# A change to a kernel

A Trainium2 kernel in raw Bass. Each change is traced through the code before it is run; then its result is given, and at the end why.

## The inputs

From the reference program:

~~~python
D_MODEL = 1024
BATCH = 1
SEQ = 256
DEPTH = 2
DEC_BATCH = 8
DEC_SEQ = 1
PAST_LEN = 2048
PAGE_SIZE = 128
D_MIX = D_MODEL
W_A = D_MIX // 2
RG_BLOCKS = 8
RG_BW = W_A // RG_BLOCKS
CONV_W = 4
RG_C = 8.0
W_B = D_MIX - W_A
HG_HEADS = 4
HG_DK = W_B // HG_HEADS
HG_DV = W_B // HG_HEADS
HK = HG_HEADS * HG_DK
HG_CHUNK = 64
D_IN = 2 * W_A + 2 * HK + 2 * W_B
D_FF = ((8 * D_MODEL // 3 + 255) // 256) * 256
N_EXPERTS = 8
TOP_K = 2
N_DENSE = (DEPTH + 1) // 2
N_MOE = DEPTH // 2
EPS = 1e-6
kernel_name = "hymba_style_rglru_hgrn2_moe_adaln_decode"
F32 = jnp.float32
_drawn_inputs = setup_inputs
def setup_inputs(seed: int = 0) -> dict:
    key = jax.random.key(seed)
    ks = iter(jax.random.split(key, 40))
    def nrm(shape, scale=1.0):
        return jax.random.normal(next(ks), shape, F32) * scale
    u = jax.random.uniform(next(ks), (DEPTH, W_A), F32, minval=0.9, maxval=0.999)
    s = u ** (1.0 / RG_C)
    rg_lambda = jnp.log(s) - jnp.log1p(-s)
    return {
        "x_prompt": nrm((BATCH, SEQ, D_MODEL)),
        "x_sample": nrm((DEC_BATCH, DEC_SEQ, D_MODEL)),
        "c_prompt": nrm((BATCH, D_MODEL)),
        "c_sample": nrm((DEC_BATCH, D_MODEL)),
        "state_rglru_h": nrm((DEPTH, DEC_BATCH, W_A)),
        "state_rglru_conv": nrm((DEPTH, DEC_BATCH, CONV_W - 1, W_A)),
        "state_hgrn": nrm((DEPTH, DEC_BATCH, HG_HEADS, HG_DK, HG_DV), 0.5),
        "mod_w": nrm((DEPTH, D_MODEL, 6 * D_MODEL), 0.5 * D_MODEL ** -0.5),
        "mod_b": nrm((DEPTH, 6 * D_MODEL), 0.02),
        "norm1_g": 1.0 + nrm((DEPTH, D_MODEL), 0.02),
        "norm2_g": 1.0 + nrm((DEPTH, D_MODEL), 0.02),
        "w_in": nrm((DEPTH, D_MODEL, D_IN), D_MODEL ** -0.5),
        "conv_w": nrm((DEPTH, CONV_W, W_A), CONV_W ** -0.5),
        "conv_b": nrm((DEPTH, W_A), 0.02),
        "rg_wa": nrm((DEPTH, RG_BLOCKS, RG_BW, RG_BW), RG_BW ** -0.5),
        "rg_ba": nrm((DEPTH, W_A), 0.02),
        "rg_wx": nrm((DEPTH, RG_BLOCKS, RG_BW, RG_BW), RG_BW ** -0.5),
        "rg_bx": nrm((DEPTH, W_A), 0.02),
        "rg_lambda": rg_lambda,
        "rg_out_g": 1.0 + nrm((DEPTH, W_A), 0.02),
        "hg_lb_logits": nrm((DEPTH, HK), 0.1),
        "hg_norm_g": 1.0 + nrm((DEPTH, W_B), 0.02),
        "w_out": nrm((DEPTH, D_MIX, D_MODEL), D_MIX ** -0.5),
        "ffn_w1": nrm((N_DENSE, D_MODEL, D_FF), D_MODEL ** -0.5),
        "ffn_w3": nrm((N_DENSE, D_MODEL, D_FF), D_MODEL ** -0.5),
        "ffn_w2": nrm((N_DENSE, D_FF, D_MODEL), D_FF ** -0.5),
        "router_w": nrm((N_MOE, D_MODEL, N_EXPERTS), D_MODEL ** -0.5),
        "moe_w1": nrm((N_MOE, N_EXPERTS, D_MODEL, D_FF), D_MODEL ** -0.5),
        "moe_w3": nrm((N_MOE, N_EXPERTS, D_MODEL, D_FF), D_MODEL ** -0.5),
        "moe_w2": nrm((N_MOE, N_EXPERTS, D_FF, D_MODEL), D_FF ** -0.5),
        "final_g": 1.0 + nrm((D_MODEL,), 0.02),
    }
def setup_inputs(seed=0):
    import zlib
    import numpy as np
    out = dict(_drawn_inputs(seed))
    spreads = {}
    factors = {'norm1_g': 2.754,
     'norm2_g': 4.389,
     'rg_ba': 8.0,
     'rg_bx': 6.847,
     'rg_out_g': 23.43,
     'hg_norm_g': 8.0,
     'final_g': 7.749}
    for name, (base, spread) in spreads.items():
        noise = np.random.default_rng([zlib.crc32(name.encode()), seed]).standard_normal(out[name].shape)
        drawn = base * np.exp(spread * noise) if base else spread * noise
        out[name] = __import__('jax').numpy.asarray(drawn.astype(out[name].dtype))
    for name, factor in factors.items():
        out[name] = (out[name] * factor).astype(out[name].dtype)
    return out
~~~

## The kernel

This version passes the check below. Parts that the changes do not touch are left out, as marked.

~~~python
import concourse.bass as bass
from concourse import mybir
from contextlib import ExitStack
D = 1024
T = 256
NS = 8
N = T + NS
P = 128
KC = D // P
L = 2
WA = 512
AC = WA // P
H = 4
U = 3072 // P
F = 2816
FC = F // P
NE = 8
CW = 4
EPS = 1e-6
COND = 1 + NS
LOT = 128
MAXLOTS = NE + 2 * N // (LOT + 1)
G = F // 256
R = 9
SLAB = 2048
LEVELS = 8
def trunk(nc, a, o):
# ... lines 28 to 30 left out
    ALU = mybir.AluOpType
    ACT = mybir.ActivationFunctionType
    AX = mybir.AxisListType
    ctx = ExitStack()
    with ctx:
        def sb(name, shape, dt=fp32):
            return ctx.enter_context(nc.sbuf_tensor(name, shape, dt))
        def sem(name):
            return ctx.enter_context(nc.semaphore(name))
        ring = sb("ring", [P, R, SLAB])
        xT = sb("xT", [P, KC, N])
        hT = sb("hT", [P, KC, N])
        par = sb("par", [P, 5 * P])
        modT = sb("modT", [P, L, 6 * KC, COND])
        uT = sb("uT", [P, U * N])
        mixed = nc.sbuf_base
        yT = sb("yT", [P, KC, N])
        AT = sb("AT", [P, 2, H, P])
        ATx = sb("ATx", [P, H, P])
        vtok = sb("vtok", [P, 2, H, P])
        S = sb("S", [P, NS * H, P])
        oT = sb("oT", [P, H, N])
        bT = sb("bT", [P, H, T])
        xaP = sb("xaP", [P, AC, CW - 1 + T])
        gw = sb("gw", [P, 2, AC, P])
        mixed_end = nc.sbuf_base
        short = nc.sbuf_base
        ar = sb("ar", [P, 7 * H * N])
# ... lines 59 to 62 left out
        before = sb("before", [P, P])
# ... lines 64 to 79 left out
        f32r = mybir.dt.float32r
        def split_at(name, n, offset, words):
            return [[nc.alloc_sbuf_tensor_at(f"{name}_{part}{i}", [P, words], f32r,
                                             offset=offset + 4 * words * (2 * i + x))
                     for i in range(n)] for x, part in enumerate(("hi", "lo"))]
        assert 6 * 4 * SLAB <= mixed_end - mixed
        wH, wL = split_at("slab", 3, mixed, SLAB)
        (hH,), (hL,) = split_at("tokens", 1, short + 4 * 4608, 1024)
        aH, aL = split_at("act", 2, short, 256)
        ps = [ctx.enter_context(nc.psum_tensor(f"ps{i}", [P, 512], fp32)) for i in range(8)]
        u = uT[:, :].rearrange("p (c n) -> p c n", n=N)
        XA, GA, QB, FB, IB, GB = (u[:, 4 * i:4 * i + 4, :] for i in range(6))
        prow = uT[:, 0:5 * P].rearrange("p (t c) -> p t c", c=P)
        xrow = uT[:, 1024:1024 + 3 * D].rearrange("p (t c) -> p t c", c=D)
        modrow = hT[0:COND, :, :].rearrange("p c n -> p (c n)")[:, 0:512].rearrange("p (i n) -> p i n", i=2)
        yrow = xrow
        act = uT[:, 0:FC * N].rearrange("p (c n) -> p c n", n=N)
        h2tok = uT[:, 0:3 * D].rearrange("p (t c) -> p t c", c=D)
        acc = uT[:, 3 * D:3 * D + KC * N].rearrange("p (c n) -> p c n", n=N)
        rt = uT[:, 5184:5184 + 24 * 3 * NE].rearrange("p (n t e) -> p n t e", t=3, e=NE)
        W4 = H * N
        def lot(i):
            return ar[:, i * W4:(i + 1) * W4].rearrange("p (h n) -> p h n", n=N)
        xc, rg, ig, ag, mu, gt, g2 = (lot(i) for i in range(7))
        LD = [ar[:, 1024 * i:1024 * (i + 1)] for i in range(2)]
        LW = [ar[:, 2048 + 1024 * i:3072 + 1024 * i] for i in range(2)]
# ... lines 106 to 113 left out
        gat = ar[:, 3456:3840].rearrange("p (t j) -> p t j", j=LOT)
        gatT = ar[:, 3840:3840 + N]
        stmp = ar[:, 4224:4608].rearrange("p (t j) -> p t j", j=LOT)
        fsg = [ar[:, 4608 + N * i:4608 + N * (i + 1)] for i in range(2)]
        sfin = ar[:, 5120:5632]
        MODB, G1, G2 = 0, 96, 112
        CWW, CB, BA, BX, LAM, OG, LBL, HG, FG, CP = 128, 160, 168, 176, 184, 192, 200, 208, 216, 224
        CS, SH, SCV = 256, 320, 384
        class Stream:
            def __init__(self):
                self.pos = self.n = 0
                self.loads = [0] * R
                self.user = [None] * R
            def take(self):
                s = self.pos % R
                before_, self.user[s] = self.user[s], self.n
                self.pos += 1
                self.n += 1
                self.loads[s] += 1
                return s, self.loads[s], before_
            def align(self):
                self.pos += -self.pos % R
        IT = 4 * R
        LS = 3 * G
        def mod_rows(n):
            return ps[0 if n < MOD_DONE[0] and n % 2 else 7][0:COND, 0:256]
        def mod_columns(n, count=1):
            o_ = 2 * COND * (n - max(x for x in (0,) + MOD_DONE if x <= n))
            return ps[6][:, o_:o_ + 2 * COND * count].rearrange("p (c b) -> p c b", b=COND)
        full = [sem(f"slot_full{i}") for i in range(R)]
        used = sem("slab_used")
# ... lines 145 to 148 left out
        s_S = sem("sample_state_loaded")
# ... lines 150 to 163 left out
        s_h = sem("h_ready")
# ... lines 165 to 201 left out
        s_osp = sem("o_sample_psum")
# ... lines 203 to 209 left out
        s_oc = sem("vector_outputs")
        s_ocp = sem("vector_outputs_transposed")
        s_or = sem("vector_output_rows")
        s_fp = sem("ffn_up_psum")
        s_fs = sem("ffn_silu")
        s_fa = sem("ffn_act")
        s_fd = sem("ffn_down_psum")
        s_fx = sem("ffn_down_used")
        s_lg = sem("logits_psum")
        s_lgc = sem("logits_used")
# ... lines 220 to 245 left out
        s_ft = sem("final_transposed")
        s_fr = sem("final_rows")
        s_out = sem("outputs_stored")
        c_dve = sem("dve_chain")
        c_lot = sem("choice_step")
        c_act = sem("act_chain")
        c_pool = sem("pool_chain")
        outs = [0]
        class Chain:
            def __init__(self, eng, s, base=0):
                self.eng, self.s, self.n, self.base = eng, s, 0, base
            def __call__(self, ins):
                self.n += 1
                ins.then_inc(self.s, 1)
                self.eng.wait_ge(self.s, self.base + self.n)
        def wide(x, n):
            return x.unsqueeze(len(x.shape)).broadcast_to(list(x.shape) + [n])
        def slots(eng, i):
            def at(t):
                s = t % R
                per = len(range(s, LS, R))
                eng.wait_ge(full[s], i * (16 * per) + 16 * (LOADS[s] + t // R + 1))
                return ring[:, s, :]
            return at
        block = ctx.enter_context(nc.Block())
        @block.sync
        def _(sp):
            st = Stream()
            def load(src, base_used=None):
                s, _, prev = st.take()
                if prev is not None:
                    sp.wait_ge(used, prev + 1)
                w = src.shape[1] * src.shape[2]
                dst = ring[:, s, 0:w].rearrange("p (k n) -> p k n", k=src.shape[1])
                sp.dma_start(dst, src).then_inc(full[s], 16)
            def projections(n0, n1):
                for n in range(n0, n1):
                    l, g = divmod(n, MG)
                    load(a["mod_w"][l].rearrange("(k p) n -> p k n", p=P)[:, :, g * 256:(g + 1) * 256])
# ... lines 285 to 337 left out
        def _(pool):
# ... lines 339 to 352 left out
                      allow_small_or_imprecise_dtypes=True))
            ch(g.iota(ar[:, 0:P].bitcast(i32), pattern=[[1, P]], base=0, channel_multiplier=0))
            ch(g.iota(ar[:, P:2 * P].bitcast(i32), pattern=[[0, P]], base=0, channel_multiplier=1))
            ch(g.memset(AT[:], 0.0))
            g.memset(xaP[:, :, 0:CW - 1], 0.0).then_inc(s_cst, 1)
            for l in range(L):
                pool.wait_ge(s_S, 16 * (l + 1))
                pool.wait_ge(s_f, l + 1)
                fb = FB[:, :, T:N].rearrange("p h b -> p b h")
# ... lines 362 to 366 left out
        def _(pe):
            st = Stream()
            mm = nc.tensor.matmul
            def slab():
                s, n, _ = st.take()
                pe.wait_ge(full[s], 16 * n)
                return ring[:, s, :]
            pe.wait_ge(s_cst, 1)
# ... lines 375 to 390 left out
            def turn_rows():
                n = mods[1]
                pe.wait_ge(s_mev, n + 1)
                if n in MOD_DONE:
                    pe.wait_ge(s_mod, MOD_DONE.index(n) + 1)
                for c in range(2):
                    last = nc.tensor.transpose(mod_columns(n)[:, c, :], modrow[:, n % 2, c * P:(c + 1) * P],
                                               ident[0:COND, 0:COND])
                last.then_inc(s_mtr, 1)
                mods[1] += 1
# ... lines 401 to 415 left out
            def mean_square(n, l):
                pe.wait_ge(s_sq, n)
                for k in range(KC):
                    last = mm(ps[0][:, 0:N], mean[D][:], yT[:, k, :], start=(k == 0), stop=(k == KC - 1))
                last.then_inc(s_ms, 1)
            def layer(l):
# ... lines 422 to 510 left out
                for b in range(NS):
                    for h in range(H):
                        c = h * NS + b
                        last = mm(ps[4][:, c:c + 1], S[:, b * H + h, :], QB[:, h, T + b:T + b + 1],
                                  start=True, stop=True)
                last.then_inc(s_osp, 1)
                project(FILL[l][3])
                pe.wait_ge(s_os, l + 1)
# ... lines 519 to 525 left out
                for g in range(4):
                    w = slab()[:, 0:2048].rearrange("p (k n) -> p k n", k=KC)
                    for m in range(2):
# ... lines 529 to 534 left out
                        if m == 0:
                            last.then_inc(s_wp, 1)
                    last.then_inc(used, 1)
                pe.wait_ge(s_oc, l + 1)
                nc.tensor.transpose(ps[4][0:80, 0:P], outc[:, :], ident[:]).then_inc(s_ocp, 1)
                mean_square(2 * l + 2, l)
                pe.wait_ge(s_h, 2 * l + 2)
            def dense():
                for g in range(G):
                    w1 = slab()[:, 0:2048].rearrange("p (k n) -> p k n", k=KC)
                    w3 = slab()[:, 0:2048].rearrange("p (k n) -> p k n", k=KC)
                    for m in range(2):
                        c = 2 * g + m
                        if c >= 3:
                            pe.wait_ge(s_fa, c - 2)
                        for x, w in enumerate((w1, w3)):
                            for k in range(KC):
                                last = mm(ps[c % 3 * 2 + x][:, 0:N], w[:, k, m * P:(m + 1) * P], hT[:, k, :],
                                          start=(k == 0), stop=(k == KC - 1))
                            if m == 0 and x == 1:
                                last.then_inc(s_fp, 1)
                            elif m == 1:
                                last.then_inc(used, 1)
                pe.wait_ge(s_fa, FC)
                for q in range(4):
                    if q >= 2:
                        pe.wait_ge(s_fx, 2 * q - 2)
                    for i, (k0, k1) in enumerate(DOWN):
                        w = slab()[:, 0:(k1 - k0) * 256].rearrange("p (k n) -> p k n", k=k1 - k0)
                        for m in range(2):
                            for k in range(k0, k1):
                                last = mm(ps[q % 2 * 2 + m][:, 0:N], w[:, k - k0, m * P:(m + 1) * P],
                                          act[:, k, :], start=(k == 0), stop=(k == FC - 1))
                            if i == 2 and m == 0:
                                last.then_inc(s_fd, 1)
                        last.then_inc(used, 1)
            def route():
                rows = (P, P, NS)
                pe.wait_ge(s_rtr, 16)
                for t in range(3):
                    for k in range(KC):
                        last = mm(ps[1][0:rows[t], t * NE:(t + 1) * NE], hT[:, k, t * P:t * P + rows[t]],
                                  rtr[:, k, :], start=(k == 0), stop=(k == KC - 1))
                last.then_inc(s_lg, 1)
                for t in range(3):
                    for q in range(2):
                        n = 2 * t + q
                        if n >= 2:
                            pe.wait_ge(s_htk, n - 1)
                        for c in range(4):
                            last = nc.tensor.transpose(ps[2 + n % 2][0:rows[t], c * P:(c + 1) * P],
                                                       hT[:, 4 * q + c, t * P:t * P + rows[t]], ident[:])
                        last.then_inc(s_htp, 1)
                pe.wait_ge(s_msk, 1)
                m = rt[:, 2]
                for t in range(3):
                    o_ = ps[0][0:rows[t], t * NE:(t + 1) * NE]
                    for s in range(t):
                        mm(o_, ones[:, 0:rows[t]], m[:, s, :], start=(s == 0), stop=False)
                    mm(o_, before[0:rows[t], 0:rows[t]], m[0:rows[t], t, :], start=(t == 0), stop=True)
                for t in range(3):
                    last = mm(ps[0][:, 3 * NE:4 * NE], ones[0:rows[t], :], m[0:rows[t], t, :],
                              start=(t == 0), stop=(t == 2))
                last.then_inc(s_rk, 1)
            def gather(n, q):
                pe.wait_ge(s_sel, n + 1)
                for c in range(4 * q, 4 * q + 4):
                    for t in range(3):
                        last = mm(ps[7][:, c % 4 * P:c % 4 * P + P],
                                  h2tok[0:ROWS[t], t, c * P:(c + 1) * P], sel[0:ROWS[t], t, :],
                                  start=(t == 0), stop=(t == 2))
                last.then_inc(s_gth, 1)
            def turn_gates():
                for t in range(3):
                    last = nc.tensor.transpose(ps[7][:, t * P:t * P + ROWS[t]], gat[0:ROWS[t], t, :],
                                               ident[0:ROWS[t], 0:ROWS[t]])
                last.then_inc(s_gTp, 1)
            def products(out, x, xl, w, wl, start, stop):
                mm(out, x, w, start=start, stop=False)
                mm(out, x, wl, start=False, stop=False)
                return mm(out, xl, w, start=False, stop=stop)
            def moe():
                pe.wait_ge(s_tab, 1)
                lots = pe.value_load(tab[0:1, 0:1], min_val=NE, max_val=MAXLOTS)
# ... lines 619 to 699 left out
        def _(act_):
            A = nc.scalar.activation
            ch = Chain(act_, c_act)
            def rows(name, tile, r0, src, n):
                act_.dma_start(prow[r0:r0 + n, tile, :], src).then_inc(s_row, 16)
            def flat(x, names):
                return x.rearrange(names, p=P)
# ... lines 707 to 729 left out
            def gate_weights(l):
                for x, name in enumerate(("rg_wa", "rg_wx")):
                    for half in range(2):
                        src = a[name][l].rearrange("(c two) i j -> two i c j", two=2)[half]
                        act_.dma_start(gw[64 * half:64 * half + 64, x, :, 64 * half:64 * half + 64], src)\
                            .then_inc(s_gw, 16)
# ... lines 736 to 751 left out
            def mod_row(count):
                for n in range(rowed[0], rowed[0] + count):
                    act_.wait_ge(used, MOD_SLAB[n] + 1)
                    A(modrow[:, n % 2, :], mod_rows(n), ACT.Copy).then_inc(s_mev, 1)
                rowed[0] += count
            mod_row(MOD_DONE[0])
            def rsqrt(out, in_):
                ch(A(out, in_, ACT.Ln, bias=eps[:, 0:1]))
                return A(out, out, ACT.Exp, scale=-0.5)
            def norm(n):
                if n == 0:
                    act_.wait_ge(s_xT, KC)
                else:
                    act_.wait_ge(s_x, n)
                A(yT[:, :, :], xT[:, :, :], ACT.Square).then_inc(s_sq, 1)
            def layer(l):
# ... lines 768 to 834 left out
                ch(A(keT[:, 0], ps[4][:, :].rearrange("p (h e) -> p h e", h=H), ACT.Copy))
                A(keT[:, 1], ps[5][:, :].rearrange("p (h e) -> p h e", h=H), ACT.Copy).then_inc(s_keT, 1)
                act_.wait_ge(s_op, l + 1)
                ch(A(oT[:, 0:2, 0:T], ps[0][:, :].rearrange("p (h t) -> p h t", h=2), ACT.Copy))
# ... lines 839 to 841 left out
                act_.wait_ge(s_kp, l + 1)
                A(sfin, ps[5][:, :], ACT.Copy).then_inc(s_sfs, 1)
                act_.wait_ge(s_sfs, l + 1)
                act_.dma_start(o["new_S_prompt"][l, 0].rearrange("h d e -> d h e"),
                               sfin.rearrange("p (h e) -> p h e", h=H)).then_inc(s_out, 16)
                outs[0] += 1
                mod_row(sum(fill[2]))
                act_.wait_ge(s_osp, l + 1)
                ch(A(oT[:, :, T:N], ps[4][:, 0:H * NS].rearrange("p (h b) -> p h b", h=H), ACT.Copy))
                A(yT[:, AC:, :], oT[:, :, :], ACT.Square).then_inc(s_os, 1)
                mod_row(fill[3])
                act_.wait_ge(s_vbd, NS * (l + 1))
                act_.dma_start(o["new_S_sample"][l].rearrange("b h d e -> d (b h) e"), S[:, :, :])\
                    .then_inc(s_out, 16)
                outs[0] += 1
                act_.wait_ge(s_oms, l + 1)
                for h in range(H):
                    ch(A(LN_OUT(h), ps[h][:, 0:N], ACT.Ln, bias=eps[:, 0:1]))
                A(ar[:, 0:W4], ar[:, 0:W4], ACT.Exp, scale=-0.5).then_inc(s_ors, 1)
                mod_row(fill[4])
                assert rowed[0] == MOD_DONE[l + 1]
                if l + 1 < L:
                    act_.wait_ge(s_out, 16 * outs[0])
                    act_.wait_ge(s_osp, l + 1)
                    act_.dma_start(S[:, :, :], a["state_hgrn"][l + 1].rearrange("b h d e -> d (b h) e"))\
                        .then_inc(s_S, 16)
                    gate_weights(l + 1)
                act_.wait_ge(s_ocp, l + 1)
                A(outr[l][:, :], ps[4][0:80, 0:P], ACT.Copy).then_inc(s_or, 1)
                act_.wait_ge(s_or, l + 1)
                for dst, r0, n_ in (
                        (o["new_h_prompt"][l, 0].rearrange("(c p) -> c p", p=P), 0, 4),
                        (o["new_h_sample"][l].rearrange("b (c p) -> (b c) p", p=P), 4, 32),
                        (o["new_conv_prompt"][l, 0].rearrange("j (c p) -> (j c) p", p=P), 36, 12)):
                    act_.dma_start(dst, outr[l][r0:r0 + n_, :]).then_inc(s_out, 16)
                    outs[0] += 1
                for b in range(NS):
                    act_.dma_start(o["new_conv_sample"][l, b, CW - 2].rearrange("(c p) -> c p", p=P),
                                   outr[l][48 + 4 * b:52 + 4 * b, :]).then_inc(s_out, 16)
                    outs[0] += 1
                norm(2 * l + 1)
                act_.wait_ge(s_ms, 3 * l + 3)
                rsqrt(rs[:, :], ps[0][:, 0:N]).then_inc(s_rs, 1)
            def LN_OUT(h):
                return ar[:, h * N:(h + 1) * N]
            layer(0)
            for c in range(FC):
                if c % 2 == 0:
                    act_.wait_ge(s_fp, c // 2 + 1)
                else:
                    act_.wait_ge(used, FFN + c + 1)
                if c >= 2:
                    act_.wait_ge(s_fa, c - 1)
                A(fsg[c % 2], ps[c % 3 * 2][:, 0:N], ACT.Silu).then_inc(s_fs, 1)
            layer(1)
            rws = (P, P, NS)
            for n in range(6):
                act_.wait_ge(s_htp, n + 1)
                A(h2tok[0:rws[n // 2], n // 2, n % 2 * 512:n % 2 * 512 + 512], ps[2 + n % 2][0:rws[n // 2], :],
                  ACT.Copy).then_inc(s_htk, 1)
            act_.wait_ge(s_red, 1)
            A(rt[:, 20, :, 0], rt[:, 19, :, 0], ACT.Exp).then_inc(s_re, 1)
# ... lines 904 to 906 left out
            def gathered(n, q):
                act_.wait_ge(s_gth, n * 2 + q + 1)
                cp(hgH[:, 4 * q:4 * q + 4, :], ps[7][:, :].rearrange("p (c j) -> p c j", c=4)).then_inc(s_hgH, 1)
            def outputs(n):
                act_.wait_ge(used, n * LS + SLABS)
                for m in range(2):
                    cp(ytok[:, m * 512:(m + 1) * 512], ps[4 + m][:, :]).then_inc(s_yt, 1)
            act_.wait_ge(s_out, 16 * outs[0])
            gathered(0, 0)
            gathered(0, 1)
            with act_.Fori(0, lots) as i:
                slot = slots(act_, i)
                for t in range(LS):
                    w = slot(t)
                    act_.wait_ge(used, i * LS + SLABS + t - 2)
                    cp(wH[t % 3][:, :], w).then_inc(s_hi, 1)
                    if t == 2:
                        outputs(i)
                    if t in FORM_AT:
                        g = FORM_AT[t]
                        act_.wait_ge(used, i * LS + SLABS + LOT_ORDER.index((0, g)) + 1)
                        if g >= 2:
                            act_.wait_ge(s_mua, i * G + g - 1)
# ... lines 930 to 939 left out
            act_.wait_ge(s_x, 2 * L)
            A(yT[:, :, :], xT[:, :, :], ACT.Square).then_inc(s_sq, 1)
            act_.wait_ge(s_ms, 3 * L + 1)
            rsqrt(rs[:, :], ps[0][:, 0:N]).then_inc(s_rs, 1)
# ... lines 944 to 954 left out
        def _(dve):
            V = nc.vector
# ... lines 957 to 1000 left out
            def mod_batch(i):
                n0, n1 = ((0,) + MOD_DONE)[i:i + 2]
                dve.wait_ge(s_mtr, n1)
                tt(modT[:, :, :, :].rearrange("p l c b -> p (l c) b")[:, 2 * n0:2 * n1, :],
                   mod_columns(n0, n1 - n0), wide(par[:, MODB + 2 * n0:MODB + 2 * n1], COND), ALU.add)\
                    .then_inc(s_mod, 1)
            mod_batch(0)
            dve.wait_ge(s_mod, 1)
            def modulate(l, which, gcol):
                sc = modT[:, l, (3 * which + 1) * KC:(3 * which + 2) * KC, :]
                shf = modT[:, l, 3 * which * KC:(3 * which + 1) * KC, :]
                ch(stt(modA[:, :, :], sc, 1.0, wide(par[:, gcol + KC * l:gcol + KC * (l + 1)], COND),
                       ALU.add, ALU.mult))
                dve.wait_ge(s_rs, 3 * l + (1 if which == 0 else 3))
                ch(tt(hT[:, :, :], xT[:, :, :], rs[:, :].unsqueeze(1).broadcast_to([P, KC, N]), ALU.mult))
                for c in range(KC):
                    ts(hT[:, c, 0:T], hT[:, c, 0:T], modA[:, c, 0:1], shf[:, c, 0:1], ALU.mult, ALU.add)
                ch(tt(hT[:, :, T:N], hT[:, :, T:N], modA[:, :, 1:COND], ALU.mult))
                tt(hT[:, :, T:N], hT[:, :, T:N], shf[:, :, 1:COND], ALU.add).then_inc(s_h, 1)
            def residual(l, part, c, bank):
                gate = modT[:, l, (3 * part + 2) * KC + c, :]
                stt(xT[:, c, 0:T], bank[:, 0:T], gate[:, 0:1], xT[:, c, 0:T], ALU.mult, ALU.add)
                ch(tt(sm[:, 11, 0:NS], bank[:, T:N], gate[:, 1:COND], ALU.mult))
                return tt(xT[:, c, T:N], xT[:, c, T:N], sm[:, 11, 0:NS], ALU.add)
            def layer(l):
                modulate(l, 0, G1)
                dve.wait_ge(s_fe, l + 1)
                ch(ts(FB, FB, 1.0, None, ALU.add))
                ch(V.reciprocal(FB, FB))
                for h in range(H):
                    ins = ts(FB[:, h, :], FB[:, h, :], omlb[:, l, h:h + 1], lb[:, l, h:h + 1], ALU.mult, ALU.add)
                ch(ins)
                ch(ts(oT[:, :, 0:T], FB[:, :, 0:T], 2.0 ** -60, None, ALU.max))
                ts(bT[:, :, :], FB[:, :, 0:T], 2.0 ** -60, None, ALU.min).then_inc(s_f, 1)
                dve.wait_ge(s_tq, l + 1)
                ch(stt(QB, g2, 1.0, QB, ALU.add, ALU.mult))
# ... lines 1037 to 1110 left out
                def diff(v):
                    h2 = 1 << (v - 1)
                    b4 = bT[:, :, :].rearrange("p h (n two i) -> p (h n) two i", two=2, i=h2)
                    d4 = LD[v % 2].rearrange("p (n two i) -> p n two i", two=2, i=h2)
                    mid = b4[:, :, 0, h2 - 1:h2]
                    n = b4.shape[1]
                    midb = mid.broadcast_to([P, n, h2])
                    ch(tt(d4[:, :, 1, :], b4[:, :, 1, :], midb, ALU.subtract))
                    tt(d4[:, :, 0, :], midb, b4[:, :, 0, :], ALU.subtract).then_inc(s_ld, 1)
                def take(v):
                    dve.wait_ge(s_lp, (LEVELS + 1) * l + v + 1)
                    if l or v:
                        dve.wait_ge(s_lc, (LEVELS + 1) * l + v)
                    if v == LEVELS:
                        V.tensor_copy(ATx[:, :, :], ps[0][:, :].rearrange("p (h t) -> p h t", h=H))\
                            .then_inc(s_lc, 1)
                        return
                    for t in range(2):
                        ins = V.copy_predicated(AT[:, t], mask[:, v, :].unsqueeze(1).broadcast_to([P, H, P]),
                                                ps[2 * (v % 2) + t][:, :].rearrange("p (h t) -> p h t", h=H))
                    ins.then_inc(s_lc, 1)
# ... lines 1132 to 1161 left out
                ch(tt(yT[:, AC:, :], oT[:, :, :], ar[:, 0:W4].rearrange("p (h n) -> p h n", n=N), ALU.mult))
                tt(yT[:, AC:, :], yT[:, AC:, :], GB, ALU.mult).then_inc(s_y, 1)
                mod_batch(l + 1)
                dve.wait_ge(s_mod, l + 2)
                for c in range(KC):
                    if c % 2 == 0:
                        dve.wait_ge(s_wp, 4 * l + c // 2 + 1)
                    else:
                        dve.wait_ge(used, W_OUT[l] + c // 2 + 1)
                    if c:
                        dve.wait_ge(s_x1, KC * l + c)
                    ins = residual(l, 0, c, ps[c % 4])
                    ins.then_inc(s_x1, 1)
                dve.wait_ge(s_x1, KC * (l + 1))
                dve.sem_inc(s_x, 1)
                modulate(l, 1, G2)
            layer(0)
            for c in range(FC):
                dve.wait_ge(s_fs, c + 1)
                tt(act[:, c, :], fsg[c % 2], ps[c % 3 * 2 + 1][:, 0:N], ALU.mult).then_inc(s_fa, 1)
            for c in range(KC):
                if c % 2 == 0:
                    dve.wait_ge(s_fd, c // 2 + 1)
                else:
                    dve.wait_ge(used, FFN + 2 * G + 3 * (c // 2 + 1))
                if c:
                    dve.wait_ge(s_fx, c)
                residual(0, 1, c, ps[c // 2 % 2 * 2 + c % 2]).then_inc(s_fx, 1)
            dve.wait_ge(s_fx, KC)
            dve.sem_inc(s_x, 1)
            layer(1)
# ... lines 1193 to 1207 left out
            tt(MSK, OH0, OH1, ALU.add).then_inc(s_msk, 1)
            tt(rt[:, 19, :, 0], TOP[:, :, 1], TOP[:, :, 0], ALU.subtract).then_inc(s_red, 1)
            dve.wait_ge(s_re, 1)
            ch(ts(wts[:, :, 0], rt[:, 20, :, 0], 1.0, None, ALU.add))
# ... lines 1212 to 1246 left out
            def gathered(n, q):
                dve.wait_ge(s_hgH, n * 2 + q + 1)
                tt(hgL[:, 4 * q:4 * q + 4, :], ps[7][:, :].rearrange("p (c j) -> p c j", c=4),
                   hgH[:, 4 * q:4 * q + 4, :].bitcast(fp32), ALU.subtract).then_inc(s_hgL, 1)
            TILES = [(slice(0, ROWS[t]), t) for t in range(3)]
# ... lines 1252 to 1270 left out
            with dve.Fori(0, lots) as i:
                slot = slots(dve, i)
                for t in range(LS):
# ... lines 1274 to 1298 left out
                    if t in CHOOSE_AT:
                        step = CHOOSE_AT[t]
                        dve.wait_ge(c_lot, i * 2 + step) if step else dve.wait_ge(s_sel, i + 1)
                        choice(step).then_inc(c_lot if step < 2 else s_sel, 1)
                gathered(i + 1, 1)
            for c in range(KC):
# ... lines 1305 to 1315 left out
ORDER = (3, 2, 0, 4, 1, 5)
ORDER_SLABS = tuple(2 * g + h for g in ORDER for h in range(2))
DOWN = ((0, 8), (8, 16), (16, 22))
PARAM_LOADS = 4 + 7 + 4 + 2
LN64 = 6 * 0.6931471805599453
MG = 24
MOD_DONE = (8, 32, 48)
FILL = ((4, (1,) * 9, (1,) * 8, 2, 1), (4, (1,) * 9, (0, 0, 0, 0, 0, 0, 0, 1), 1, 1))
assert all(a + sum(b) + sum(c) + d + e == MOD_DONE[l + 1] - MOD_DONE[l]
           for l, (a, b, c, d, e) in enumerate(FILL))
W_IN = (MOD_DONE[0], MOD_DONE[1] + 16 + 34)
W_OUT = tuple(W_IN[l] + 12 + MOD_DONE[l + 1] - MOD_DONE[l] for l in range(2))
FFN = W_OUT[0] + 4
assert FFN + 34 == W_IN[1]
MOD_SLAB = tuple(range(8)) + tuple(W_IN[l] + 12 + i for l in range(2) for i in range(MOD_DONE[l + 1] - MOD_DONE[l]))
SLABS = W_OUT[1] + 4
def _loads():
    n = [0] * R
    for pos in range(SLABS):
        n[pos % R] += 1
    return n
LOADS = _loads()
ROWS = (P, P, NS)
LOT_ORDER = tuple(x for g in range(G) for x in ([(0, g), (1, g)] + ([(2, g - 1)] if g else []))) + ((2, G - 1),)
FORM_AT = {LOT_ORDER.index((0, g + 1)) if g < G - 1 else 3 * G - 1: g for g in range(G)}
TURN_AT = {LOT_ORDER.index((0, g + 1)) if g < G - 1 else 3 * G - 2: g for g in range(G)}
SCATTER_AT = {4 + 2 * c: c for c in range(KC)}
ADD_AT = {t + 3: c for t, c in SCATTER_AT.items()}
CHOOSE_AT = {25 + k: k for k in range(3)}
GATES_AT = 22
DOWN_AT = {LOT_ORDER.index((2, g)): g for g in range(G)}
_INS = ["x_prompt", "x_sample", "c_prompt", "c_sample", "state_rglru_h", "state_rglru_conv", "state_hgrn",
# ... lines 1348 to 1350 left out
_OUTS = [("y_prompt", (1, T, D)), ("y_sample", (NS, 1, D)), ("new_h_prompt", (L, 1, WA)),
# ... lines 1352 to 1354 left out
def kernel(**inputs):
# ... lines 1356 to 1359 left out
    arrays, ins, outs = {}, {}, {}
    for name in _INS:
        x = np.ascontiguousarray(inputs[name])
        arrays[f"in_{name}"] = x
        ins[name] = nc.dram_tensor(f"in_{name}", x.shape, mybir.dt.from_np(x.dtype), kind="ExternalInput").ap()
    for name, shape in _OUTS:
        outs[name] = nc.dram_tensor(f"out_{name}", shape, mybir.dt.float32, kind="ExternalOutput").ap()
# ... lines 1367 to 1370 left out
~~~

## The check

Each version is built for the chip and then run in the instruction-level simulator with its race detector on. The run must end, and the outputs must be finite and agree with the reference within bounds. A version can fail by a data race, a semaphore race, a deadlock, NaN or inf, wrong values, a read of memory that it has not written, or a refusal by the build. The simulator fills memory that was never written with NaN and refuses most reads of bytes that still belong to an earlier tile.

## Change 1, to the kernel above

~~~diff
--- before.py
+++ after.py
@@ -39,18 +39,21 @@
             return ctx.enter_context(nc.semaphore(name))
         ring = sb("ring", [P, R, SLAB])
         xT = sb("xT", [P, KC, N])
+        h_at = nc.sbuf_base
         hT = sb("hT", [P, KC, N])
         par = sb("par", [P, 5 * P])
         modT = sb("modT", [P, L, 6 * KC, COND])
+        u_at = nc.sbuf_base
         uT = sb("uT", [P, U * N])
         mixed = nc.sbuf_base
-        yT = sb("yT", [P, KC, N])
         AT = sb("AT", [P, 2, H, P])
         ATx = sb("ATx", [P, H, P])
         vtok = sb("vtok", [P, 2, H, P])
         S = sb("S", [P, NS * H, P])
         oT = sb("oT", [P, H, N])
         bT = sb("bT", [P, H, T])
+        yT = sb("yT", [P, KC, N])
+        kept = nc.sbuf_base
         xaP = sb("xaP", [P, AC, CW - 1 + T])
         gw = sb("gw", [P, 2, AC, P])
         mixed_end = nc.sbuf_base
@@ -86,6 +89,10 @@
         wH, wL = split_at("slab", 3, mixed, SLAB)
         (hH,), (hL,) = split_at("tokens", 1, short + 4 * 4608, 1024)
         aH, aL = split_at("act", 2, short, 256)
+        assert 4 * (4 * SLAB + KC * N) <= kept - mixed
+        fhH, fhL, faH, faL = (nc.alloc_sbuf_tensor_at(name, [P, n, N], f32r, offset=at_) for name, n, at_ in (
+            ("h_hi", KC, mixed + 16 * SLAB), ("h_lo", KC, h_at), ("ffn_act_hi", FC, u_at),
+            ("ffn_act_lo", FC, short)))
         ps = [ctx.enter_context(nc.psum_tensor(f"ps{i}", [P, 512], fp32)) for i in range(8)]
         u = uT[:, :].rearrange("p (c n) -> p c n", n=N)
         XA, GA, QB, FB, IB, GB = (u[:, 4 * i:4 * i + 4, :] for i in range(6))
@@ -93,7 +100,6 @@
         xrow = uT[:, 1024:1024 + 3 * D].rearrange("p (t c) -> p t c", c=D)
         modrow = hT[0:COND, :, :].rearrange("p c n -> p (c n)")[:, 0:512].rearrange("p (i n) -> p i n", i=2)
         yrow = xrow
-        act = uT[:, 0:FC * N].rearrange("p (c n) -> p c n", n=N)
         h2tok = uT[:, 0:3 * D].rearrange("p (t c) -> p t c", c=D)
         acc = uT[:, 3 * D:3 * D + KC * N].rearrange("p (c n) -> p c n", n=N)
         rt = uT[:, 5184:5184 + 24 * 3 * NE].rearrange("p (n t e) -> p n t e", t=3, e=NE)
@@ -114,7 +120,7 @@
         gat = ar[:, 3456:3840].rearrange("p (t j) -> p t j", j=LOT)
         gatT = ar[:, 3840:3840 + N]
         stmp = ar[:, 4224:4608].rearrange("p (t j) -> p t j", j=LOT)
-        fsg = [ar[:, 4608 + N * i:4608 + N * (i + 1)] for i in range(2)]
+        fsg, fac = ([ar[:, (FC + i + k) * N:(FC + i + k + 1) * N] for i in range(2)] for k in (0, 2))
         sfin = ar[:, 5120:5632]
         MODB, G1, G2 = 0, 96, 112
         CWW, CB, BA, BX, LAM, OG, LBL, HG, FG, CP = 128, 160, 168, 176, 184, 192, 200, 208, 216, 224
@@ -210,10 +216,14 @@
         s_oc = sem("vector_outputs")
         s_ocp = sem("vector_outputs_transposed")
         s_or = sem("vector_output_rows")
-        s_fp = sem("ffn_up_psum")
+        s_fhH = sem("h_hi")
+        s_fhL = sem("h_lo")
+        s_fwH = sem("ffn_slab_hi")
+        s_fwL = sem("ffn_slab_lo")
         s_fs = sem("ffn_silu")
         s_fa = sem("ffn_act")
-        s_fd = sem("ffn_down_psum")
+        s_faH = sem("ffn_act_hi")
+        s_faL = sem("ffn_act_lo")
         s_fx = sem("ffn_down_used")
         s_lg = sem("logits_psum")
         s_lgc = sem("logits_used")
@@ -353,7 +363,6 @@
                       allow_small_or_imprecise_dtypes=True))
             ch(g.iota(ar[:, 0:P].bitcast(i32), pattern=[[1, P]], base=0, channel_multiplier=0))
             ch(g.iota(ar[:, P:2 * P].bitcast(i32), pattern=[[0, P]], base=0, channel_multiplier=1))
-            ch(g.memset(AT[:], 0.0))
             g.memset(xaP[:, :, 0:CW - 1], 0.0).then_inc(s_cst, 1)
             for l in range(L):
                 pool.wait_ge(s_S, 16 * (l + 1))
@@ -539,35 +548,43 @@
                 nc.tensor.transpose(ps[4][0:80, 0:P], outc[:, :], ident[:]).then_inc(s_ocp, 1)
                 mean_square(2 * l + 2, l)
                 pe.wait_ge(s_h, 2 * l + 2)
+            def products(out, x, xl, w, wl, start, stop):
+                mm(out, x, w, start=start, stop=False)
+                mm(out, x, wl, start=False, stop=False)
+                return mm(out, xl, w, start=False, stop=stop)
             def dense():
-                for g in range(G):
-                    w1 = slab()[:, 0:2048].rearrange("p (k n) -> p k n", k=KC)
-                    w3 = slab()[:, 0:2048].rearrange("p (k n) -> p k n", k=KC)
-                    for m in range(2):
-                        c = 2 * g + m
-                        if c >= 3:
-                            pe.wait_ge(s_fa, c - 2)
-                        for x, w in enumerate((w1, w3)):
+                pe.wait_ge(s_fhL, 2)
+                for d in range(FS):
+                    slab()
+                    pe.wait_ge(s_fwL, d + 1)
+                    if d < 2 * G:
+                        g, x = divmod(d, 2)
+                        if x == 0 and g >= 2:
+                            pe.wait_ge(s_fa, 2 * g - 2)
+                        w, wl = (y[d % 2][:, :].rearrange("p (k n) -> p k n", k=KC) for y in (wH, wL))
+                        for m in range(2):
+                            ms = slice(m * P, (m + 1) * P)
                             for k in range(KC):
-                                last = mm(ps[c % 3 * 2 + x][:, 0:N], w[:, k, m * P:(m + 1) * P], hT[:, k, :],
-                                          start=(k == 0), stop=(k == KC - 1))
-                            if m == 0 and x == 1:
-                                last.then_inc(s_fp, 1)
-                            elif m == 1:
-                                last.then_inc(used, 1)
-                pe.wait_ge(s_fa, FC)
-                for q in range(4):
-                    if q >= 2:
-                        pe.wait_ge(s_fx, 2 * q - 2)
-                    for i, (k0, k1) in enumerate(DOWN):
-                        w = slab()[:, 0:(k1 - k0) * 256].rearrange("p (k n) -> p k n", k=k1 - k0)
+                                last = products(ps[g % 2 * 4 + x * 2 + m][:, 0:N], w[:, k, ms], wl[:, k, ms],
+                                                fhH[:, k, :], fhL[:, k, :], k == 0, k == KC - 1)
+                    else:
+                        q, i = divmod(d - 2 * G, 3)
+                        k0, k1 = DOWN[i]
+                        if i == 0:
+                            if q < 2:
+                                pe.wait_ge(s_fa, FC - 2 + 2 * q)
+                            else:
+                                pe.wait_ge(s_fx, 2 * q - 2)
+                        pe.wait_ge(s_faL, k1)
+                        w, wl = (y[d % 2][:, 0:(k1 - k0) * 256].rearrange("p (k n) -> p k n", k=k1 - k0)
+                                 for y in (wH, wL))
                         for m in range(2):
+                            ms = slice(m * P, (m + 1) * P)
                             for k in range(k0, k1):
-                                last = mm(ps[q % 2 * 2 + m][:, 0:N], w[:, k - k0, m * P:(m + 1) * P],
-                                          act[:, k, :], start=(k == 0), stop=(k == FC - 1))
-                            if i == 2 and m == 0:
-                                last.then_inc(s_fd, 1)
-                        last.then_inc(used, 1)
+                                last = products(ps[(q + 1) % 2 * 4 + m][:, 0:N], w[:, k - k0, ms],
+                                                wl[:, k - k0, ms], faH[:, k, :], faL[:, k, :],
+                                                k == 0, k == FC - 1)
+                    last.then_inc(used, 1)
             def route():
                 rows = (P, P, NS)
                 pe.wait_ge(s_rtr, 16)
@@ -609,10 +626,6 @@
                     last = nc.tensor.transpose(ps[7][:, t * P:t * P + ROWS[t]], gat[0:ROWS[t], t, :],
                                                ident[0:ROWS[t], 0:ROWS[t]])
                 last.then_inc(s_gTp, 1)
-            def products(out, x, xl, w, wl, start, stop):
-                mm(out, x, w, start=start, stop=False)
-                mm(out, x, wl, start=False, stop=False)
-                return mm(out, xl, w, start=False, stop=stop)
             def moe():
                 pe.wait_ge(s_tab, 1)
                 lots = pe.value_load(tab[0:1, 0:1], min_val=NE, max_val=MAXLOTS)
@@ -860,11 +873,8 @@
                 A(ar[:, 0:W4], ar[:, 0:W4], ACT.Exp, scale=-0.5).then_inc(s_ors, 1)
                 mod_row(fill[4])
                 assert rowed[0] == MOD_DONE[l + 1]
+                stored = outs[0]
                 if l + 1 < L:
-                    act_.wait_ge(s_out, 16 * outs[0])
-                    act_.wait_ge(s_osp, l + 1)
-                    act_.dma_start(S[:, :, :], a["state_hgrn"][l + 1].rearrange("b h d e -> d (b h) e"))\
-                        .then_inc(s_S, 16)
                     gate_weights(l + 1)
                 act_.wait_ge(s_ocp, l + 1)
                 A(outr[l][:, :], ps[4][0:80, 0:P], ACT.Copy).then_inc(s_or, 1)
@@ -880,19 +890,39 @@
                                    outr[l][48 + 4 * b:52 + 4 * b, :]).then_inc(s_out, 16)
                     outs[0] += 1
                 norm(2 * l + 1)
+                if l == 0:
+                    act_.wait_ge(s_out, 16 * stored)
+                    for d in range(2):
+                        ffn_slab(d)
                 act_.wait_ge(s_ms, 3 * l + 3)
                 rsqrt(rs[:, :], ps[0][:, 0:N]).then_inc(s_rs, 1)
             def LN_OUT(h):
                 return ar[:, h * N:(h + 1) * N]
+            def ffn_slab(d):
+                s_, loads, width = FFN_SLOT[d]
+                act_.wait_ge(full[s_], 16 * loads)
+                if d >= 2:
+                    act_.wait_ge(used, FFN + d - 1)
+                A(wH[d % 2][:, 0:width], ring[:, s_, 0:width], ACT.Copy).then_inc(s_fwH, 1)
             layer(0)
-            for c in range(FC):
-                if c % 2 == 0:
-                    act_.wait_ge(s_fp, c // 2 + 1)
-                else:
-                    act_.wait_ge(used, FFN + c + 1)
-                if c >= 2:
-                    act_.wait_ge(s_fa, c - 1)
-                A(fsg[c % 2], ps[c % 3 * 2][:, 0:N], ACT.Silu).then_inc(s_fs, 1)
+            for half in range(2):
+                act_.wait_ge(s_h, 2)
+                c = slice(4 * half, 4 * half + 4)
+                A(fhH[:, c, :], hT[:, c, :], ACT.Copy).then_inc(s_fhH, 1)
+            for d in range(2, FS):
+                ffn_slab(d)
+                if d % 2 == 0 and d <= 2 * G:
+                    g = d // 2 - 1
+                    act_.wait_ge(s_fa, 2 * g) if g else None
+                    for m in range(2):
+                        A(fsg[m], ps[g % 2 * 4 + m][:, 0:N], ACT.Silu).then_inc(s_fs, 1)
+                if d % 2 == 0 and 4 <= d <= 2 * G + 2:
+                    g = d // 2 - 2
+                    for m in range(2):
+                        act_.wait_ge(s_fa, 2 * g + m + 1)
+                        A(faH[:, 2 * g + m, :], fac[m], ACT.Copy).then_inc(s_faH, 1)
+            act_.wait_ge(used, FFN + FS)
+            act_.dma_start(S[:, :, :], a["state_hgrn"][1].rearrange("b h d e -> d (b h) e")).then_inc(s_S, 16)
             layer(1)
             rws = (P, P, NS)
             for n in range(6):
@@ -1024,6 +1054,7 @@
                 return tt(xT[:, c, T:N], xT[:, c, T:N], sm[:, 11, 0:NS], ALU.add)
             def layer(l):
                 modulate(l, 0, G1)
+                ch(V.memset(AT[:, :, :, :], 0.0))
                 dve.wait_ge(s_fe, l + 1)
                 ch(ts(FB, FB, 1.0, None, ALU.add))
                 ch(V.reciprocal(FB, FB))
@@ -1174,19 +1205,45 @@
                     ins.then_inc(s_x1, 1)
                 dve.wait_ge(s_x1, KC * (l + 1))
                 dve.sem_inc(s_x, 1)
+                if l == 0:
+                    for d in range(2):
+                        ffn_slab(d)
                 modulate(l, 1, G2)
+            def ffn_slab(d):
+                s_, _, width = FFN_SLOT[d]
+                dve.wait_ge(s_fwH, d + 1)
+                tt(wL[d % 2][:, 0:width], ring[:, s_, 0:width], wH[d % 2][:, 0:width].bitcast(fp32),
+                   ALU.subtract).then_inc(s_fwL, 1)
+            def ffn_residual(q):
+                dve.wait_ge(used, FFN + 2 * G + 3 * q + 3)
+                for c in (2 * q, 2 * q + 1):
+                    if c:
+                        dve.wait_ge(s_fx, c)
+                    residual(0, 1, c, ps[(q + 1) % 2 * 4 + c % 2]).then_inc(s_fx, 1)
             layer(0)
-            for c in range(FC):
-                dve.wait_ge(s_fs, c + 1)
-                tt(act[:, c, :], fsg[c % 2], ps[c % 3 * 2 + 1][:, 0:N], ALU.mult).then_inc(s_fa, 1)
-            for c in range(KC):
-                if c % 2 == 0:
-                    dve.wait_ge(s_fd, c // 2 + 1)
-                else:
-                    dve.wait_ge(used, FFN + 2 * G + 3 * (c // 2 + 1))
-                if c:
-                    dve.wait_ge(s_fx, c)
-                residual(0, 1, c, ps[c // 2 % 2 * 2 + c % 2]).then_inc(s_fx, 1)
+            for half in range(2):
+                dve.wait_ge(s_fhH, half + 1)
+                c = slice(4 * half, 4 * half + 4)
+                tt(fhL[:, c, :], hT[:, c, :], fhH[:, c, :].bitcast(fp32), ALU.subtract).then_inc(s_fhL, 1)
+            for d in range(2, FS):
+                ffn_slab(d)
+                if d % 2 and d <= 2 * G + 1:
+                    g = d // 2 - 1
+                    dve.wait_ge(used, FFN + 2 * g + 2)
+                    for m in range(2):
+                        dve.wait_ge(s_fs, 2 * g + m + 1)
+                        if g:
+                            dve.wait_ge(s_faL, 2 * g - 1 + m)
+                        tt(fac[m], fsg[m], ps[g % 2 * 4 + 2 + m][:, 0:N], ALU.mult).then_inc(s_fa, 1)
+                if d % 2 == 0 and 4 <= d <= 2 * G + 2:
+                    g = d // 2 - 2
+                    for m in range(2):
+                        dve.wait_ge(s_faH, 2 * g + m + 1)
+                        tt(faL[:, 2 * g + m, :], fac[m], faH[:, 2 * g + m, :].bitcast(fp32), ALU.subtract)\
+                            .then_inc(s_faL, 1)
+                if d >= 2 * G + 4 and (d - 2 * G - 4) % 3 == 0:
+                    ffn_residual((d - 2 * G - 4) // 3)
+            ffn_residual(3)
             dve.wait_ge(s_fx, KC)
             dve.sem_inc(s_x, 1)
             layer(1)
@@ -1326,7 +1383,10 @@
 W_IN = (MOD_DONE[0], MOD_DONE[1] + 16 + 34)
 W_OUT = tuple(W_IN[l] + 12 + MOD_DONE[l + 1] - MOD_DONE[l] for l in range(2))
 FFN = W_OUT[0] + 4
-assert FFN + 34 == W_IN[1]
+FS = 2 * G + 4 * len(DOWN)
+assert FFN + FS == W_IN[1]
+FFN_SLOT = [((FFN + d) % R, (FFN + d) // R + 1, SLAB if d < 2 * G else
+             256 * (DOWN[(d - 2 * G) % 3][1] - DOWN[(d - 2 * G) % 3][0])) for d in range(FS)]
 MOD_SLAB = tuple(range(8)) + tuple(W_IN[l] + 12 + i for l in range(2) for i in range(MOD_DONE[l + 1] - MOD_DONE[l]))
 SLABS = W_OUT[1] + 4
 def _loads():
~~~

### Trace

1. Hunks in order.
- Layout: `h_at`, `u_at` and `kept` are added, and `yT` moves behind `bT`.
- Aliases: `fhH` at mixed+16*SLAB, `fhL` on `hT`, `faH` on `uT`, `faL` on `ar`. `act` goes away; `fsg` and `fac` move inside `ar`.
- Semaphores: `s_fp` and `s_fd` go; `s_fhH`, `s_fhL`, `s_fwH`, `s_fwL`, `s_faH`, `s_faL` come.
- Pool: the `AT` memset is removed; DVE clears `AT` in each layer.
- PE: `dense` uses three products per tile, `wH/wL[d % 2]`, and banks 0-7.
- ACT: `stored` is captured; the `S` reload moves behind the FFN; `ffn_slab(0)` and `(1)` run inside layer 0; a new FFN loop follows.
- DVE: matching low-part slabs, products, splits and residuals.
- Constants: `FS`, `FFN_SLOT`.

2. Do the aliases fit? Word offsets from `mixed`: AT 0-1024, ATx to 1536, vtok to 2560, S to 6656, oT to 7712, bT to 8736, yT to 10848 (`kept`), xaP to 11884, gw 11888-12912. wH[0] is 0-2048, wL[0] 2048-4096, wH[1] 4096-6144, wL[1] 6144-8192, fhH 8192-10304. The assert holds: 10304 <= 10848. xaP's zero padding and gw stay untouched by the two dense slab pairs. faL fills ar 0-5808, fsg 5808-6336, fac 6336-6864, below 7392. faH takes 5808 of uT's 6336. Space does not grow.

3. Slab constants: FFN = 8+12+24+4 = 48, FS = 22+12 = 34, and W_IN[1] = 32+50 = 82 = 48+34. FFN_SLOT[0] is slot 3, load 6; the positions of slot 3 are 3,12,21,30,39,48, so the sixth load is right.

4. Is the ring slot held until both readers finish? ACT raises `s_fwH` after its read, DVE waits for it, reads and raises `s_fwL`, and PE waits `s_fwL, d + 1` before the matmuls that raise `used`. SP's reload waits on `used`. Closed.

5. wH/wL reuse: at d=2 ACT waits `used, FFN + d - 1` = 49, so slab 0 is finished; DVE's wL write follows through `s_fwH` 3. At d=33 the wait is 80, slab 31 done. Closed.

6. Up banks: g=0 uses 0-3, g=1 uses 4-7, and g=2 waits s_fa 2, so both products of g=0 have been read. Silu for g=0 runs at d=2 behind used 49 (slab 0). DVE at d=3 waits used 50, then s_fs 1 and 2. Middle, g=5: ACT at d=12 has used 59 (slab 10 done), DVE at d=13 waits used 60. Last, g=10: Silu at d=22, product at d=23. `fsg` reuse waits s_fa 2g, and that is supplied at DVE's d=2g+1, needing only earlier ACT slabs.

7. `fac`: DVE for g=1, m=0 waits s_faL 1, which DVE itself issued at d=4 after s_faH 1. For g=10 it waits s_faL 20, issued at d=22. faH follows `s_fa, 2 * g + m + 1`. No cycle appears.

8. Down: d=22 uses banks 4,5 after s_fa 20, so g=9 has been read; it needs s_faL 8. d=24 needs s_faL 22, issued by DVE at its d=24 after slab 24; ACT's slab 24 needs used 71, PE's slab 22 only. q=1 uses banks 0,1 after s_fa 22. Residual 0 at d=26 waits used 73, slabs 22-24. q=2 at d=28 waits s_fx 2. Residuals 1 and 2 run at d=29 and 32, the last after the loop; q=3 waits s_fx 4. Closed.

9. h split: ACT waits s_h 2, copies chunks 0-3; DVE subtracts in place onto the same bytes after s_fhH 1 while ACT reads chunks 4-7, which are disjoint. fhH covers bT and yT; yT's last PE read is `mean_square(2)`, behind s_ms, s_rs and s_h. Closed.

10. AT: DVE's `ch(V.memset(AT...))` precedes its predicated copies. In layer 1 it follows modulate's wait for s_rs 4, whose mean square PE issues after dense. That closes the removal from Pool.

11. Early slabs in layer 0: wH[0] covers AT, ATx and part of vtok; wL[0], wH[1] and wL[1] cover S. PE's reads are finished by `s_ocp`, since matmuls complete in order. Who else reads S? The store `act_.dma_start(o["new_S_sample"][l]..., S[:, :, :])` with `.then_inc(s_out, 16)`. What orders it before wH[1] is written? Only `act_.wait_ge(s_out, 16 * stored)`.

12. `stored = outs[0]` is taken after that store is counted, but the wait stands after the three outr DMAs and eight `new_conv_sample` DMAs, all of which also do `.then_inc(s_out, 16)`. Eleven further DMAs, 176 counts, may be arriving when the wait for 16*stored is tested. Counting only the printed ones (some lines are left out), layer 0 has sfin and S, so 32. The eleven can supply that without the S store having landed.

13. Does the shared ACT queue order them? The Trainium skill's DMA page says completion is not FIFO per issuing engine, that a small HWDGE transfer posts 16-k at once, and that two DMAs in flight on one semaphore let an intermediate threshold pass early. new_h_prompt has an outer size of 4, so 12 counts come immediately. The S store is 2 MiB over 16 engines. The queue does not close it.

14. Does another wait cover it? Between the outr DMAs and the slabs ACT has only norm's `s_x` 1, then `full` inside `ffn_slab`. Neither depends on the store. The removed line waited on `16 * outs[0]` with every issued DMA counted and before the eleven were issued, so no other increment could meet it. The new wait can be met by different increments on any schedule, because the eleven are always issued first. The consequence would be wH[1] or wL[0] written under the store's reads.

15. The reloaded S: ACT waits used FFN+FS before the DMA, and Pool waits `s_S` 32. Closed. f32r split outputs follow the pattern of the MoE slabs.

16. Ranking: the FFN pipeline, banks and aliases hold. The fault is the partial-count wait on `s_out`, present on every schedule as an ambiguous wait; the data race on S comes behind it, and wrong stored state depends on timing. The forecast is a semaphore race at `act_.wait_ge(s_out, 16 * stored)`.

Verdict before the run: it fails with a semaphore race (chance of passing: 12 in 100).

### Result

The version failed with a semaphore race.

~~~text
SemaphoreRace: Activation (I-5722) waits for semaphore $217 outputs_stored >= 64, which can be met by Activation (I-5444) (incremented it to 16), Activation (I-5445) (incremented it to 32), Activation (I-5662) (incremented it to 48), Activation (I-5688) (incremented it to 64) and also by Activation (I-5715) (incremented it to 192), Activation (I-5716) (incremented it to 208), Activation (I-5717) (incremented it to 224), Activation (I-5718) (incremented it to 240): on hardware the wait may pass after either.
~~~

## Trying a fix

Steps 12 and 13 found it. The message's 64 is `16 * stored`: two earlier stores, then the printed `sfin` and `S` stores (48, 64). The counts 192 to 240 belong to the last four of the eleven later DMAs. Waiting for all fifteen, 240, leaves no substitute.

~~~diff
--- before.py
+++ after.py
@@ -874,5 +874,4 @@
                 mod_row(fill[4])
                 assert rowed[0] == MOD_DONE[l + 1]
-                stored = outs[0]
                 if l + 1 < L:
                     gate_weights(l + 1)
@@ -892,5 +891,5 @@
                 norm(2 * l + 1)
                 if l == 0:
-                    act_.wait_ge(s_out, 16 * stored)
+                    act_.wait_ge(s_out, 16 * outs[0])
                     for d in range(2):
                         ffn_slab(d)
~~~

At the wait `outs[0]` is 15, so 240 needs every store issued so far, the `S` and `sfin` stores among them; later increments are issued behind the wait. All fifteen DMAs are already issued and `norm` has raised `s_sq`, so no deadlock arises. Space and semaphore counts stay as they were. The remaining risk is a second fault in the new FFN pipeline, which the first run never reached; the trace found none there. Chance of passing: 86 in 100.

The patched version passed the check.

The run confirms that the full count of 240 removes the ambiguity; the patched version was not run on a chip. The patch cures the fault but orders more than `S` and `sfin` need: ACT now also waits for the eleven row stores, giving up their overlap with the first two `ffn_slab` calls. "two earlier stores" guesses at left-out lines: the message shows only two earlier Activation increments.

## Why change 1 failed

An increment that a wait does not count is safe if it is ordered after the wait, or after the increments that the wait counts. Here the later row stores are ordered after neither. The Trainium skill's DMA page supplies the reason: completion on one issuing engine is not FIFO. Before the change, the reload's wait stood ahead of those stores.

A chip could be harmed: `ffn_slab` overwrites the bytes of `S` through `wH[1]` and `wL` while the store to `new_S_sample` may still be reading them. No run showed that corruption.

The trace in hindsight. The forecast was right. Steps 11 to 14 decided it and hold. The patched version's pass supports, in the simulator, the layout, bank and `AT` steps.

To carry over. When a wait on a shared DMA semaphore is moved below further DMAs that increment it, or its threshold is frozen earlier, check that every increment the wait does not count is ordered after the wait or after the increments it counts; otherwise raise the threshold to the full count, move the wait back above those DMAs, or give the awaited stores their own semaphore.
